# Attention layer: a separate buffer for the query-side normalised input, with earlier splitting and a reordered rotary embedding

A Trainium2 kernel in raw Bass, reviewed for correctness before it was run.

## The reference

~~~python
import jax, jax.numpy as jnp
from jax import lax
import numpy as np
D_MODEL = 1024
BATCH = 1
SEQ = 512
DEPTH = 2
DEC_BATCH = 8
DEC_SEQ = 8
PAST_LEN = 4096
PAGE_SIZE = 128
N_A_LAYERS = DEPTH // 2
N_B_LAYERS = DEPTH - N_A_LAYERS
D_RNN = D_MODEL
RG_BLOCKS = 8
RG_BLOCK_W = D_RNN // RG_BLOCKS
CONV_W = 4
RG_C = 8.0
HEAD_DIM = 64
N_HEADS = D_MODEL // HEAD_DIM
N_KV_HEADS = 4
GROUP = N_HEADS // N_KV_HEADS
WINDOW = 128
ROPE_THETA = 10000.0
N_KEYS = 128
N_EXPERTS = N_KEYS * N_KEYS
PEER_HEADS = 8
PEER_TOPK = 16
D_KEY = 256
PEER_CHUNK = 128
EPS = 1e-6
kernel_name = 'yoco_rglru_swa_sink_peer_step'
def rmsnorm(x, g):
    xf = x.astype(jnp.float32)
    y = xf * lax.rsqrt(jnp.mean(xf * xf, axis=-1, keepdims=True) + EPS)
    return (y * g.astype(jnp.float32)).astype(x.dtype)
def rope(x, pos):
    half = HEAD_DIM // 2
    inv = ROPE_THETA ** (-jnp.arange(half, dtype=jnp.float32) / half)
    ang = pos.astype(jnp.float32)[:, None] * inv[None, :]
    cos = jnp.cos(ang)[:, None, :]
    sin = jnp.sin(ang)[:, None, :]
    xf = x.astype(jnp.float32)
    x1, x2 = xf[..., :half], xf[..., half:]
    return jnp.concatenate([x1 * cos - x2 * sin, x2 * cos + x1 * sin], axis=-1).astype(x.dtype)
def causal_conv(x, buf, w, b):
    xp = jnp.concatenate([buf.astype(x.dtype), x], axis=1)
    t = x.shape[1]
    y = b
    for k in range(CONV_W):
        y = y + w[k] * xp[:, k:k + t]
    return y, xp[:, -(CONV_W - 1):]
def block_diag(x, w, b):
    xb = x.reshape(x.shape[:-1] + (RG_BLOCKS, RG_BLOCK_W))
    return jnp.einsum('btnc,ncd->btnd', xb, w).reshape(x.shape) + b
def rg_lru(x, h0, wa, ba, wx, bx, lam):
    f32 = jnp.float32
    r = jax.nn.sigmoid(block_diag(x, wa, ba).astype(f32))
    i = jax.nn.sigmoid(block_diag(x, wx, bx).astype(f32))
    log_a = -RG_C * r * jax.nn.softplus(-lam.astype(f32))
    a = jnp.exp(log_a)
    mult = jnp.sqrt(-jnp.expm1(2.0 * log_a))
    bterm = mult * i * x.astype(f32)
    bterm = bterm.at[:, 0].add(a[:, 0] * h0.astype(f32))
    def comb(lhs, rhs):
        a1, b1 = lhs
        a2, b2 = rhs
        return a1 * a2, a2 * b1 + b2
    _, h = lax.associative_scan(comb, (a, bterm), axis=1)
    return h.astype(x.dtype), h[:, -1].astype(x.dtype)
def recurrent_block(xn, conv_buf, h0, w_in, conv_w, conv_b, wa, ba, wx, bx, lam, w_out):
    proj = xn @ w_in
    gate = jax.nn.gelu(proj[..., :D_RNN], approximate=True)
    xc, new_buf = causal_conv(proj[..., D_RNN:], conv_buf, conv_w, conv_b)
    h, h_last = rg_lru(xc, h0, wa, ba, wx, bx, lam)
    return (h * gate) @ w_out, new_buf, h_last
def sink_softmax(s, mask, sink):
    s = jnp.where(mask, s, -jnp.inf)
    m = jnp.maximum(jnp.max(s, axis=-1, keepdims=True), sink)
    p = jnp.exp(s - m)
    return p / (jnp.sum(p, axis=-1, keepdims=True) + jnp.exp(sink - m))
def swa_prompt(q, k, v, sinks):
    b, t = q.shape[:2]
    c = WINDOW
    nb = t // c
    scale = HEAD_DIM ** -0.5
    qb = q.reshape(b, nb, c, N_KV_HEADS, GROUP, HEAD_DIM)
    pad = jnp.zeros((b, c, N_KV_HEADS, HEAD_DIM), k.dtype)
    kblk = jnp.concatenate([pad, k], axis=1).reshape(b, nb + 1, c, N_KV_HEADS, HEAD_DIM)
    vblk = jnp.concatenate([pad, v], axis=1).reshape(b, nb + 1, c, N_KV_HEADS, HEAD_DIM)
    kb = jnp.concatenate([kblk[:, :-1], kblk[:, 1:]], axis=2)
    vb = jnp.concatenate([vblk[:, :-1], vblk[:, 1:]], axis=2)
    blk = jnp.arange(nb)[:, None, None]
    qpos = blk * c + jnp.arange(c)[None, :, None]
    kpos = (blk - 1) * c + jnp.arange(2 * c)[None, None, :]
    mask = (kpos >= 0) & (kpos <= qpos) & (qpos - kpos < WINDOW)
    s = jnp.einsum('bnqkgd,bnskd->bnkgqs', qb, kb).astype(jnp.float32) * scale
    sink = sinks.astype(jnp.float32).reshape(N_KV_HEADS, GROUP, 1, 1)
    p = sink_softmax(s, mask[None, :, None, None], sink)
    o = jnp.einsum('bnkgqs,bnskd->bnqkgd', p.astype(v.dtype), vb)
    return o.reshape(b, t, N_HEADS * HEAD_DIM)
def swa_sample(q, kall, vall, qpos, kpos, sinks):
    b, nq = q.shape[:2]
    scale = HEAD_DIM ** -0.5
    qg = q.reshape(b, nq, N_KV_HEADS, GROUP, HEAD_DIM)
    mask = (kpos[None, :] <= qpos[:, None]) & (qpos[:, None] - kpos[None, :] < WINDOW)
    s = jnp.einsum('bqkgd,bskd->bkgqs', qg, kall).astype(jnp.float32) * scale
    sink = sinks.astype(jnp.float32).reshape(N_KV_HEADS, GROUP, 1, 1)
    p = sink_softmax(s, mask, sink)
    o = jnp.einsum('bkgqs,bskd->bqkgd', p.astype(vall.dtype), vall)
    return o.reshape(b, nq, N_HEADS * HEAD_DIM)
def peer(xn, wq, subkeys, u, v):
    shp = xn.shape
    xt = xn.reshape(-1, D_MODEL)
    t = xt.shape[0]
    q = (xt @ wq).reshape(t, PEER_HEADS, 2, D_KEY // 2)
    s = jnp.einsum('thpc,pnc->thpn', q, subkeys).astype(jnp.float32)
    sv, si = lax.top_k(s, PEER_TOPK)
    cand = sv[:, :, 0, :, None] + sv[:, :, 1, None, :]
    cv, ci = lax.top_k(cand.reshape(t, PEER_HEADS, PEER_TOPK * PEER_TOPK), PEER_TOPK)
    ia = jnp.take_along_axis(si[:, :, 0], ci // PEER_TOPK, axis=-1)
    ib = jnp.take_along_axis(si[:, :, 1], ci % PEER_TOPK, axis=-1)
    eidx = ia * N_KEYS + ib
    gate = jax.nn.softmax(cv, axis=-1).astype(xt.dtype)
    npad = (-t) % PEER_CHUNK
    nc = (t + npad) // PEER_CHUNK
    xp = jnp.pad(xt, ((0, npad), (0, 0))).reshape(nc, PEER_CHUNK, D_MODEL)
    ep = jnp.pad(eidx, ((0, npad), (0, 0), (0, 0))).reshape(nc, PEER_CHUNK, PEER_HEADS, PEER_TOPK)
    gp = jnp.pad(gate, ((0, npad), (0, 0), (0, 0))).reshape(nc, PEER_CHUNK, PEER_HEADS, PEER_TOPK)
    def chunk(args):
        xc, ec, gc = args
        hc = jax.nn.gelu(jnp.einsum('chkd,cd->chk', u[ec], xc), approximate=False)
        return jnp.einsum('chk,chkd->cd', hc * gc, v[ec])
    out = lax.map(chunk, (xp, ep, gp))
    return out.reshape(-1, D_MODEL)[:t].reshape(shp)
def trunk(x, pos, is_prompt, conv_states, h_states, kbuf, vbuf, w):
    b, t = x.shape[:2]
    new_conv, new_h = [], []
    k_new = v_new = None
    kall = vall = kpos = None
    for layer in range(DEPTH):
        if layer < N_A_LAYERS:
            a = layer
            if is_prompt:
                cb = jnp.zeros((b, CONV_W - 1, D_RNN), x.dtype)
                h0 = jnp.zeros((b, D_RNN), x.dtype)
            else:
                cb = conv_states[a]
                h0 = h_states[a]
            y, cb_new, h_last = recurrent_block(
                rmsnorm(x, w['rg_norm'][a]), cb, h0, w['rg_w_in'][a], w['rg_conv_w'][a],
                w['rg_conv_b'][a], w['rg_wa'][a], w['rg_ba'][a], w['rg_wx'][a], w['rg_bx'][a],
                w['rg_lambda'][a], w['rg_w_out'][a])
            x = x + y
            new_conv.append(cb_new)
            new_h.append(h_last)
        else:
            bi = layer - N_A_LAYERS
            if bi == 0:
                kv = (rmsnorm(x, w['kv_norm']) @ w['w_kv']).reshape(b, t, 2, N_KV_HEADS, HEAD_DIM)
                k = rope(kv[:, :, 0], pos)
                v = kv[:, :, 1]
                if is_prompt:
                    k_new, v_new = k[:, -WINDOW:], v[:, -WINDOW:]
                else:
                    kall = jnp.concatenate([kbuf.astype(k.dtype), k], axis=1)
                    vall = jnp.concatenate([vbuf.astype(v.dtype), v], axis=1)
                    kpos = jnp.concatenate([PAST_LEN - WINDOW + jnp.arange(WINDOW), pos])
                    k_new, v_new = kall[:, -WINDOW:], vall[:, -WINDOW:]
            q = rope((rmsnorm(x, w['attn_norm'][bi]) @ w['w_q'][bi]).reshape(b, t, N_HEADS, HEAD_DIM), pos)
            if is_prompt:
                o = swa_prompt(q, k, v, w['sinks'][bi])
            else:
                o = swa_sample(q, kall, vall, pos, kpos, w['sinks'][bi])
            x = x + o @ w['w_o'][bi]
        x = x + peer(rmsnorm(x, w['ffn_norm'][layer]), w['peer_wq'][layer], w['peer_subkeys'][layer],
                     w['peer_u'][layer], w['peer_v'][layer])
    return rmsnorm(x, w['final_norm']), jnp.stack(new_conv), jnp.stack(new_h), k_new, v_new
def setup_inputs(seed: int = 0) -> dict:
    key = jax.random.key(seed)
    ks = jax.random.split(key, 32)
    f32 = jnp.float32
    def nrm(k, shape, scale):
        return jax.random.normal(k, shape, f32) * scale
    def gain(k, shape):
        return 1.0 + 0.02 * jax.random.normal(k, shape, f32)
    na, nb = N_A_LAYERS, N_B_LAYERS
    a0 = jax.random.uniform(ks[10], (na, D_RNN), f32, 0.9, 0.999)
    return {
        'x_prompt': nrm(ks[0], (BATCH, SEQ, D_MODEL), 1.0),
        'x_sample': nrm(ks[1], (DEC_BATCH, DEC_SEQ, D_MODEL), 1.0),
        'state_conv': nrm(ks[2], (na, DEC_BATCH, CONV_W - 1, D_RNN), 1.0),
        'state_h': nrm(ks[3], (na, DEC_BATCH, D_RNN), 0.5),
        'cache_k': nrm(ks[4], (DEC_BATCH, WINDOW, N_KV_HEADS, HEAD_DIM), 1.0),
        'cache_v': nrm(ks[5], (DEC_BATCH, WINDOW, N_KV_HEADS, HEAD_DIM), 1.0),
        'rg_norm': gain(ks[6], (na, D_MODEL)),
        'rg_w_in': nrm(ks[7], (na, D_MODEL, 2 * D_RNN), D_MODEL ** -0.5),
        'rg_conv_w': nrm(ks[8], (na, CONV_W, D_RNN), CONV_W ** -0.5),
        'rg_conv_b': nrm(ks[9], (na, D_RNN), 0.02),
        'rg_wa': nrm(ks[11], (na, RG_BLOCKS, RG_BLOCK_W, RG_BLOCK_W), RG_BLOCK_W ** -0.5),
        'rg_ba': nrm(ks[12], (na, D_RNN), 0.02),
        'rg_wx': nrm(ks[13], (na, RG_BLOCKS, RG_BLOCK_W, RG_BLOCK_W), RG_BLOCK_W ** -0.5),
        'rg_bx': nrm(ks[14], (na, D_RNN), 0.02),
        'rg_lambda': jnp.log(a0) - jnp.log1p(-a0),
        'rg_w_out': nrm(ks[15], (na, D_RNN, D_MODEL), D_RNN ** -0.5),
        'kv_norm': gain(ks[16], (D_MODEL,)),
        'w_kv': nrm(ks[17], (D_MODEL, 2 * N_KV_HEADS * HEAD_DIM), D_MODEL ** -0.5),
        'attn_norm': gain(ks[18], (nb, D_MODEL)),
        'w_q': nrm(ks[19], (nb, D_MODEL, N_HEADS * HEAD_DIM), D_MODEL ** -0.5),
        'sinks': nrm(ks[20], (nb, N_HEADS), 1.0),
        'w_o': nrm(ks[21], (nb, N_HEADS * HEAD_DIM, D_MODEL), (N_HEADS * HEAD_DIM) ** -0.5),
        'ffn_norm': gain(ks[22], (DEPTH, D_MODEL)),
        'peer_wq': nrm(ks[23], (DEPTH, D_MODEL, PEER_HEADS * D_KEY), D_MODEL ** -0.5),
        'peer_subkeys': nrm(ks[24], (DEPTH, 2, N_KEYS, D_KEY // 2), (D_KEY // 2) ** -0.5),
        'peer_u': nrm(ks[25], (DEPTH, N_EXPERTS, D_MODEL), D_MODEL ** -0.5),
        'peer_v': nrm(ks[26], (DEPTH, N_EXPERTS, D_MODEL), 0.1),
        'final_norm': gain(ks[27], (D_MODEL,)),
    }
def reference(x_prompt, x_sample, state_conv, state_h, cache_k, cache_v,
              rg_norm, rg_w_in, rg_conv_w, rg_conv_b, rg_wa, rg_ba, rg_wx, rg_bx, rg_lambda, rg_w_out,
              kv_norm, w_kv, attn_norm, w_q, sinks, w_o,
              ffn_norm, peer_wq, peer_subkeys, peer_u, peer_v, final_norm):
    w = dict(rg_norm=rg_norm, rg_w_in=rg_w_in, rg_conv_w=rg_conv_w, rg_conv_b=rg_conv_b,
             rg_wa=rg_wa, rg_ba=rg_ba, rg_wx=rg_wx, rg_bx=rg_bx, rg_lambda=rg_lambda,
             rg_w_out=rg_w_out, kv_norm=kv_norm, w_kv=w_kv, attn_norm=attn_norm, w_q=w_q,
             sinks=sinks, w_o=w_o, ffn_norm=ffn_norm, peer_wq=peer_wq,
             peer_subkeys=peer_subkeys, peer_u=peer_u, peer_v=peer_v, final_norm=final_norm)
    pos_p = jnp.arange(x_prompt.shape[1])
    y_prompt, conv_p, h_p, k_p, v_p = trunk(x_prompt, pos_p, True, None, None, None, None, w)
    pos_s = PAST_LEN + jnp.arange(x_sample.shape[1])
    y_sample, conv_s, h_s, k_s, v_s = trunk(x_sample, pos_s, False, state_conv, state_h,
                                            cache_k, cache_v, w)
    return (y_prompt, y_sample, conv_p, h_p, k_p, v_p, conv_s, h_s, k_s, v_s)
_drawn_inputs = setup_inputs
def setup_inputs(seed=0):
    import zlib
    import numpy as np
    out = dict(_drawn_inputs(seed))
    spreads = {}
    factors = {'rg_ba': 8.0,
     'rg_bx': 7.859,
     'kv_norm': 2.856,
     'attn_norm': 8.0,
     'sinks': 12.006,
     'ffn_norm': 5.47,
     'final_norm': 9.624}
    for name, (base, spread) in spreads.items():
        noise = np.random.default_rng([zlib.crc32(name.encode()), seed]).standard_normal(out[name].shape)
        drawn = base * np.exp(spread * noise) if base else spread * noise
        out[name] = __import__('jax').numpy.asarray(drawn.astype(out[name].dtype))
    for name, factor in factors.items():
        out[name] = (out[name] * factor).astype(out[name].dtype)
    return out
~~~

## The kernel before

This version passed the check below.

Parts that the change does not touch are left out, as marked.

~~~python
from contextlib import ExitStack
import concourse.bass as bass
from concourse import mybir
F32 = mybir.dt.float32
F32R = mybir.dt.float32r
U32 = mybir.dt.uint32
ALU = mybir.AluOpType
ACT = mybir.ActivationFunctionType
X = mybir.AxisListType.X
P = 128
D = 1024
NC = D // P
TP, NB, TS = 512, 8, 8
T = TP + NB * TS
H2 = T // 2
TT = -(-T // P)
CW = 4
NH, NKV, HD = 16, 4, 64
GRP = NH // NKV
WIN = 128
NQB = TP // WIN
PH, TOPK = 8, 16
KEYS = 128
DN = 384
ND = DN // P
GB = 32
NGB = DN // GB
NA = KEYS * DN // TP
SMP = NB * TS
S0 = SMP
S1 = P
ROWS = 8
GATH = 2 * (S0 + S1)
EPS = 1e-6
BIG = -3.0e38
PAIR_ROWS = ((0, 1, 16), (1, 3, 8), (4, 4, 4), (8, 8, 1))
PAIRS = sum(n * w for _, n, w in PAIR_ROWS)
C_ID, C_IOTA, C_FOLD = 0, P, 2 * P
C_COS = C_FOLD + SMP
C_SIN = C_COS + T
C_MP = C_SIN + T
C_MS = C_MP + 2 * WIN
C_N = C_MS + WIN + TS
(N_RG, N_F0, N_KV, N_AT, N_F1, N_FIN) = (NC * i for i in range(6))
P_CW = 6 * NC
P_CB = P_CW + CW * NC
P_BA = P_CB + NC
P_BX = P_BA + NC
P_LAM = P_BX + NC
P_H0 = P_LAM + NC
P_SINK = P_H0 + NC * NB
P_SKS = P_SINK + NH
P_SK = P_SKS + 1
P_N = P_SK + 4 * KEYS
W_IN, W_A, W_X, W_OUT, W_PQ0, W_K, W_Q, W_O, W_PQ1, W_N = 0, 9, 11, 18, 26, 42, 44, 52, 60, 76
D_IN, D_A, D_X, D_OUT, D_PQ0, D_K, D_Q, D_O, D_PQ1, D_N = 0, 9, 18, 32, 40, 56, 58, 66, 74, 90
W_GATE = (8, 10, 12, 13, 14, 15, 16, 17)
D_GATE = (8, 17, 26, 27, 28, 29, 30, 31)
LATE_GATES = 5
# ... lines 60 to 67 left out
OUTS = 2
SQ = (0, NC, 2 * NC, 3 * NC + 1, 4 * NC + 1)
ORDER = (4, 5, 6, 7, 2, 3, 0, 1)
FOLD_BEHIND = 3
def chunk_added(i):
    return i + 1 + (i >= FOLD_BEHIND)
SUMMED = NC - 3
SUM_AT = {1: 0, 3: 1}
# ... lines 76 to 80 left out
EXP_S, EXP_T = 12, (22, 34, 56)
TURN_T = (32, 53, 68)
GROUP0, GROUPS_PER_TILE = 58.5, 1.5
HEAD_START = 5
SCR = 4
EARLY, LATE = (0, 1, 3), 2
HOTS = 24
GE = 8
PHID0_AT, PHID1_AT = 64, 4
KEPT = 8
DOTS_UP = 202
ROWS_V, PACE_U = 117, 55
EARLY_V = (123, 124, 125, 126)
GATES_AT = 126
# ... lines 95 to 98 left out
UNITS = NQB * NKV
S_ITEM = 4
EXP_AT, SUM_AT_UNIT, TURN_AT, MIX_AT, KEEP_AT = 3, 4, 5, 8, 12
PRS = 4
# ... lines 103 to 120 left out
PER_LAYER = {
# ... lines 122 to 148 left out
SB_LO, SB_HI = 16512, 229344
def decoder(nc, xin, consts, params, wts, wv, stconv, kcT, kc, vc, uT, u, v,
            yT, convP, hOut, kNew, vNewP, vNewS, kKeep, vKeep, convS, gate_dram, s_dram):
    with ExitStack() as ctx:
        sems = {}
        def sem(name):
            if name not in sems:
                sems[name] = ctx.enter_context(nc.semaphore(name))
            return sems[name]
        ps = ctx.enter_context(nc.psum_tensor("ps", [P, 8, 512], F32))
        base = Span(nc, SB_LO, SB_HI)
        xT = base.take("xT", [P, NC, T])
        cst = base.take("cst", [P, C_COS])
        prm = base.take("prm", [P, P_N])
        rq = base.take("rq", [P, T // 4])
# ... lines 164 to 174 left out
        x_at = base.at
        xh = base.take("xh", [P, NC, T], F32R)
        xl = base.take("xl", [P, NC, T], F32R)
        xn_at = base.at
        xn = base.take("xn", [P, NC, T])
        free_at = base.at
        ident = cst[:, C_ID:C_ID + P]
# ... lines 182 to 189 left out
        out_at = st.at
        xc = st.take("xc", [P, NC, T])
        outR = Span(nc, out_at, st.at).take("outR", [P, OUTS, NC, P])
        outL = Span(nc, out_at, st.at).take("outL", [P, OUTS, NC, P], F32R)
        rg = st.take("rg", [P, NC, T])
        ig = st.take("ig", [P, NC, T])
        sp = st.take("sp", [P, 4, NC])
        ah0 = st.take("ah0", [P, NC, NB])
        outH = st.take("outH", [P, OUTS, NC, P], F32R)
        st = Span(nc, x_at, xn_at)
        vnew = st.take("vnew", [TS, NB, NKV * HD])
        kc_sb = st.take("kc_sb", [HD, NB, NKV, WIN])
        vc_sb = st.take("vc_sb", [P, NB, NKV * HD])
        st = Span(nc, free_at, SB_HI)
        atc = st.take("atc", [P, C_N - C_COS])
        qR = st.take("qR", [P, NC, T])
        kR = st.take("kR", [P, NKV, T])
        qS = st.take("qS", [HD, NB, NH, TS])
        vtok = st.take("vtok", [P, TT, NKV * HD])
        rot_at = st.at
        rot = st.take("rot", [P, 2, T])
        rc = st.take("rc", [P, 2, T])
        wv_at = st.at
        wv_sb = st.take("wv_sb", [P, NC, NKV * HD])
        st = Span(nc, rot_at, wv_at)
        pss = st.take("pss", [P, NB, WIN + TS])
        pssT = st.take("pssT", [P, NB, P])
        st = Span(nc, wv_at, SB_HI)
        pssN = st.take("pssN", [TS, NB, P])
        prT = st.take("prT", [P, 2, 2 * GRP, P])
        pr_at = st.at
        pr = st.take("pr", [P, PRS, GRP, 2 * WIN])
        rinv = Span(nc, pr_at, SB_HI).take("rinv", [P, T])
        sm = st.take("sm", [P, PRS, 6, NB])
        smS = st.take("smS", [P, 6, NB])
        st = Span(nc, free_at, SB_HI)
        rowsB = st.take("rowsB", [P, ROWS // 2, D])
# ... lines 227 to 269 left out
        def tile_low(m):
            return low2[:, m % 8] if m >= KEYS and m % 8 < 4 else low[:, m % 4]
        def halves(lo):
            return ps[:, lo:lo + 2, 0:H2]
        def two(ap):
            return ap.rearrange("p (h t) -> p h t", h=2)
        def sbank(u):
            return ps[:, 4 * (u % 2):4 * (u % 2) + 2, :]
        def dbank(d):
            return 4 * (D_A <= d < D_A + NC or D_X <= d < D_X + NC) + 2 * (d % 2)
        def wide(b):
# ... lines 281 to 284 left out
        SCS, TURN, IOTA = 6, 6, 7
        FOLD = ORDER[0]
        OUT, OUTS_B = 6, 7
        SUM, RINV, WARM = 6, 4, 7
# ... lines 289 to 295 left out
        def _(spq):
# ... lines 297 to 299 left out
            def load_weights(lo, hi):
                for w in range(lo, hi):
# ... lines 302 to 307 left out
                    if w - 2 in (W_A, W_X):
                        spq.wait_ge(sem("tile_done"), tiles_made(w - 2))
                    elif w >= 2:
                        spq.wait_ge(sem("w_split"), splits_made(w - 2 - OUTS * (0 <= w - W_OUT - OUTS < 2)))
                    spq.dma_start(raw[:, w % 2], wts[stored_at(w)]).then_inc(sem(f"w_loaded{w % 2}"), 16)
            def experts(l):
# ... lines 314 to 325 left out
                for m in range(KEYS):
                    if m < 2:
                        spq.wait_ge(sem("w_split"), splits_made(w_end - 2 + m))
                    elif m < 4:
                        spq.wait_ge(sem("tile_done"), d_end - 3 + m)
                    else:
                        spq.wait_ge(sem("mm_done"), after("mm_done", l, m - 3))
# ... lines 333 to 358 left out
            load_weights(0, 3)
            spq.dma_start(cst[:, :], consts[:, 0:C_COS]).then_inc(sem("consts_loaded"), 16)
            load_weights(3, W_PQ0)
            load_weights(W_PQ0, W_K)
# ... lines 363 to 372 left out
            spq.wait_ge(sem("row_used"), after("row_used", 0, GATH))
            spq.dma_start(atc[:, :], consts[:, C_COS:C_N]).then_inc(sem("atc_loaded"), 16)
            spq.wait_ge(sem("mm_done"), after("mm_done", 0, 2 * KEYS))
            spq.dma_start(wv_sb[:, :, :], wv).then_inc(sem("wv_loaded"), 16)
# ... lines 377 to 382 left out
            load_weights(W_Q + 2, W_O + 2)
            spq.wait_ge(sem("tile_done"), D_O)
            for b in range(NB):
                spq.dma_start(vnew[:, b], vtok[b * TS:(b + 1) * TS, NQB]).then_inc(sem("vnew_loaded"), 16)
# ... lines 387 to 390 left out
            for c in range(0, NC, 2):
                spq.wait_ge(sem("y_ready"), c + 2)
                spq.dma_start(yT[:, c:c + 2], xn[:, c:c + 2]).then_inc(sem("out_done"), 16)
            spq.wait_ge(sem("states_out"), 48)
            spq.wait_ge(sem("out_done"), 16 * (3 + NC // 2))
        @block.gpsimd
        def _(pool):
# ... lines 398 to 413 left out
            def gate_output(f):
# ... lines 415 to 418 left out
                pool.wait_ge(sem("scanned"), f + 1)
                pool.tensor_tensor(xn[:, f], rg[:, f], gate[:, f], ALU.mult).then_inc(sem("x_whole"), 1)
            def split_weights(lo, hi):
                for w in range(lo, hi):
# ... lines 423 to 450 left out
                    if W_OUT + OUTS <= w < W_OUT + OUTS + 2:
                        pool.wait_ge(sem("tile_done"), tiles_made(w - 2 - OUTS))
                    elif n >= 2:
                        pool.wait_ge(sem("tile_done"), tiles_made(w - 2))
                    pool.tensor_copy(high[:, w % 2], raw[:, w % 2]).then_inc(sem("wh_ready"), 1)
                    pool.wait_ge(sem("wh_ready"), n + 1 - (2 * PH if w >= W_K else 0))
# ... lines 457 to 489 left out
        def _(act):
            def square(s):
                if s > 1:
                    act.activation(eps[:, 1:2], eps[:, 0:1], ACT.Sqrt)
                if s in (2, 4):
                    l = s // 2 - 1
                    act.wait_ge(sem("row_used"), after("row_used", l, GATH))
                    for i, c in enumerate(ORDER):
                        if i == FOLD_BEHIND:
                            act.wait_ge(sem("y_added"), after("y_added", l, i + 1))
                            act.activation(xn[:, :, TP:T], xT[:, :, TP:T], ACT.Square).then_inc(sem("sq_ready"), 1)
                        act.wait_ge(sem("y_added"), after("y_added", l, chunk_added(i)))
                        act.activation(xn[:, c, 0:TP], xT[:, c, 0:TP], ACT.Square).then_inc(sem("sq_ready"), 1)
                    act.wait_ge(sem("sum_done"), s + 1)
                    act.activation(rq[:, :], ps[:, SUM, 0:T // 4], ACT.Sqrt, bias=eps[:, 0:1]).then_inc(sem("rms_ready"), 1)
                    return
                for c in range(NC):
                    if s:
                        act.wait_ge(sem("d_free"), (D_OUT, D_O)[s // 3] + c + 1)
                    elif c % 4 == 0:
                        act.wait_ge(sem(f"x_loaded{c // 4}"), 16)
                    act.activation(xn[:, c], xT[:, c], ACT.Square).then_inc(sem("sq_ready"), 1)
                    if s and c >= NC - 2:
                        high_weight(s // 3, c - NC + 2)
                if not s:
                    act.wait_ge(sem("ones_ready"), 1)
                    act.activation(eps[:, 1:2], eps[:, 0:1], ACT.Sqrt)
                    act.wait_ge(sem("params_loaded"), 16)
                act.wait_ge(sem("sum_done"), s + 1)
                act.activation(rq[:, :], ps[:, SUM, 0:T // 4], ACT.Sqrt, bias=eps[:, 0:1]).then_inc(sem("rms_ready"), 1)
            def high_weight(l, f):
                w = (W_PQ0, W_PQ1)[l] + f
                act.wait_ge(sem(f"w_loaded{w % 2}"), 16 * loads_made(w))
                act.wait_ge(sem("tile_done"), tiles_made(w - 2))
                act.activation(high[:, w % 2], raw[:, w % 2], ACT.Copy).then_inc(sem("qh_ready"), 1)
            def split_x(k):
                for c in range(NC):
                    act.wait_ge(sem("x_whole"), k * NC + c + 1)
                    act.activation(xh[:, c], xn[:, c], ACT.Copy).then_inc(sem("xh_ready"), 1)
            def rg_lru():
                square(0)
                act.activation(sp[:, 0], prm[:, P_LAM:P_LAM + NC], ACT.Exp, scale=-1.0
                               ).then_inc(sem("softplus_step"), 1)
                split_x(X_IN)
                act.wait_ge(sem("softplus_step"), 2)
                act.activation(sp[:, 2], sp[:, 1], ACT.Ln).then_inc(sem("softplus_step"), 1)
                act.wait_ge(sem("pad_ready"), 1)
                act.wait_ge(sem("st_loaded"), 16)
                for f in range(NC):
                    d = D_IN + f
                    b = dbank(d)
                    act.wait_ge(sem("tile_done"), d + 1)
                    act.activation(xpre[:, f, CW - 1:CW - 1 + H2], ps[:, b, 0:H2], ACT.Copy)
                    act.activation(xpre[:, f, CW - 1 + H2:CW - 1 + TP], ps[:, b + 1, 0:TP - H2], ACT.Copy
                                   ).then_inc(sem("pre_copied"), 1)
                    act.activation(xpreS[:, f, :, CW - 1:],
                                   ps[:, b + 1, TP - H2:H2].rearrange("p (b s) -> p b s", b=NB),
                                   ACT.Copy).then_inc(sem("d_free"), 1)
                def take_gate(f):
                    act.wait_ge(sem("tile_done"), D_GATE[f] + 1)
                    act.activation(two(gate[:, f]), halves(dbank(D_GATE[f])), ACT.Copy).then_inc(sem("d_free"), 1)
                def gelu_gate(f):
                    act.wait_ge(sem("d_free"), D_GATE[f] + 1)
                    act.activation(gate[:, f], gate[:, f], ACT.Gelu_apprx_tanh).then_inc(sem("gate_ready"), 1)
                def gelu_late_gate(f):
                    act.wait_ge(sem("tile_done"), D_GATE[f] + 1)
                    act.activation(two(gate[:, f]), halves(dbank(D_GATE[f])), ACT.Gelu_apprx_tanh
                                   ).then_inc(sem("d_free"), 1)
                for k, (d0, dst, bias) in enumerate(((D_A, rg, P_BA), (D_X, ig, P_BX))):
                    take_gate(k)
                    for f in range(NC):
                        act.wait_ge(sem("tile_done"), d0 + f + 1)
                        act.activation(two(dst[:, f]), halves(dbank(d0 + f)), ACT.Sigmoid,
                                       bias=prm[:, bias + f:bias + f + 1]).then_inc(sem("d_free"), 1)
                act.wait_ge(sem("d_free"), D_X + NC)
# ... lines 565 to 585 left out
            def queries(l):
                d0 = (D_PQ0, D_PQ1)[l]
                def copy_scores(j):
# ... lines 589 to 592 left out
                    act.activation(sc[:, j % SCR].rearrange("p t k -> p (t k)"), ps[:, 4 + j % 2, 0:n], ACT.Copy)
                    act.activation(scL[:, j], ps[:, 4 + j % 2, n:], ACT.Copy).then_inc(sem("sc_copied"), 1)
                for f in range(2 * PH):
                    act.wait_ge(sem("tile_done"), d0 + f + 1)
                    if f + 2 < 2 * PH:
                        high_weight(l, f + 2)
                    else:
                        high_tile(l, f + 2 - 2 * PH)
                    if f >= 6:
                        act.wait_ge(sem("sc_done"), after("sc_done", l, f - 5))
                        act.wait_ge(sem("ss_done"), after("ss_done", l, (f - 6) // 4 + 1))
                    act.activation(two(qT[:, f % 6]), halves(dbank(d0 + f)), ACT.Copy).then_inc(sem("d_free"), 1)
                    if f:
                        copy_scores(f - 1)
                high_tile(l, 2)
                copy_scores(2 * PH - 1)
            def high_tile(l, m):
# ... lines 610 to 615 left out
                elif m:
                    act.wait_ge(sem("tile_done"), (D_K, D_N)[l] - 2 + m)
                act.activation(high[:, (m + 2) % 3], tile_raw(m), ACT.Copy).then_inc(sem("hi_ready"), 1)
            def hidden(l):
                def store_pair(p):
# ... lines 621 to 623 left out
                def copy_slots(t):
                    act.wait_ge(sem("turned"), after("turned", l, t + 1))
                    act.activation(slotT[:, :, t * P:(t + 1) * P],
                                   ps[:, TURN, 0:3 * P].rearrange("p (a t) -> p a t", a=3),
                                   ACT.Copy).then_inc(sem("slot_ready"), 1)
                def weigh_ones(g):
                    act.wait_ge(sem("ones_made"), after("ones_made", l, g + 1))
# ... lines 631 to 634 left out
                def copy_gates(g):
# ... lines 636 to 639 left out
                    act.activation(gblk[:, b % 2, :, g * 4 % GB:g * 4 % GB + 4],
                                   ps[:, 2 + g % 2, :].rearrange("p (t k) -> p k t", t=4),
                                   ACT.Copy).then_inc(sem("g_copied"), 1)
                def hand_over_gates():
                    act.activation(gt[:, 0, NGB - 1].rearrange("p (n t) -> p n t", t=GB),
# ... lines 645 to 687 left out
            def high_hidden(l, n):
# ... lines 689 to 691 left out
                if n == 0:
                    act.activation(hh[:, 0, DN:TP], ident, ACT.Copy, scale=0.0)
                act.activation(hh[:, n % 3, 0:DN], sring[:, n // 2 % 4, n % 2], ACT.Copy
                               ).then_inc(sem("hh_ready"), 1)
            def output(l):
# ... lines 697 to 701 left out
                    if n == PHID1_AT:
                        act.wait_ge(sem("row_used"), after("row_used", l, S0 + S1))
                        act.activation(phid[:, S0:], phid[:, S0:], ACT.Gelu).then_inc(sem("phid_ready"), 1)
            def rope_shift(first_tile, n):
                for f in range(n):
                    d = first_tile + f
                    act.wait_ge(sem("tile_done"), d + 1)
                    if d - D_K >= 2:
                        act.wait_ge(sem("roped"), d - D_K - 1)
                    for q in range(4):
                        src = 32 * (q ^ 1)
                        ins = act.activation(two(rot[32 * q:32 * q + 32, d % 2]),
                                             ps[src:src + 32, dbank(d):dbank(d) + 2, 0:H2], ACT.Copy)
                    ins.then_inc(sem("rot_ready"), 1)
            def attention():
                split_x(X_KV)
                act.activation(two(rinv[:, :]), halves(RINV), ACT.Copy).then_inc(sem("rinv_kept"), 1)
                rope_shift(D_K, 2)
                act.wait_ge(sem("v_done"), 1)
                act.activation(vtok[:, 0:4].rearrange("p (b t) n -> p b (t n)", b=2), ps[:, 4:6, :], ACT.Copy)
                act.activation(vtok[0:NB * TS, 4], ps[0:NB * TS, 6, 0:NKV * HD], ACT.Copy
                               ).then_inc(sem("v_ready"), 1)
                act.wait_ge(sem("tile_done"), D_Q)
                split_x(X_AT)
                rope_shift(D_Q, NC)
                def exps(u):
                    p, m = pr[:, u % PRS], sm[:, u % PRS]
                    act.wait_ge(sem("pmax"), item_of(u) + 1)
                    for g in range(GRP):
                        act.activation(p[:, g], p[:, g], ACT.Exp, bias=m[:, 1, g:g + 1],
                                       accum_out=m[:, 2, g:g + 1])
                    act.activation(m[:, 3, 0:GRP], m[:, 3, 0:GRP], ACT.Exp).then_inc(sem("pexp"), 1)
                exps(0)
                exps(1)
                for u in range(UNITS):
                    act.wait_ge(sem("pturn"), u + 1)
                    if u >= 2:
                        act.wait_ge(sem("p_out"), u - 1)
                    act.activation(prT[:, u % 2].rearrange("p (b j) k -> p b (j k)", b=2), ps[:, 2:4, :],
                                   ACT.Copy).then_inc(sem("prT_ready"), 1)
                    if u + 2 < UNITS:
                        exps(u + 2)
# ... lines 744 to 747 left out
                    if u == TURN_AT:
                        act.wait_ge(sem("sturn"), 1)
                        act.activation(pssT[:, :, :].rearrange("p (b j) k -> p b (j k)", b=2), ps[:, 2:4, :],
                                       ACT.Copy).then_inc(sem("pssT_ready"), 1)
                    if u == TURN_AT + 1:
                        act.wait_ge(sem("sturn"), 2)
                        act.activation(pssN[:, :, :].rearrange("p (b j) k -> p b (j k)", b=2), ps[0:TS, 2:4, :],
                                       ACT.Copy).then_inc(sem("pssT_ready"), 1)
                split_x(X_O)
            rg_lru()
            for l in range(2):
# ... lines 759 to 761 left out
                square((1, 3)[l])
                split_x((X_F0, X_F1)[l])
                queries(l)
                hidden(l)
                output(l)
            square(4)
        @block.vector
        def _(dve):
            chain = Chain(dve, sem("dve_chain"))
            def add_squares(s, c):
                dve.wait_ge(sem("sq_ready"), SQ[s] + c + 1)
                if c > 1:
                    dve.wait_ge(sem("sq_added"), SUMMED * SUM_AT[s] + c - 1)
                dve.tensor_tensor(xn[:, 0], xn[:, 0], xn[:, c], ALU.add).then_inc(sem("sq_added"), 1)
            def norm_stats(s):
                dve.wait_ge(sem("rms_ready"), s + 1)
                dve.reciprocal(rq[:, :], rq[:, :]).then_inc(sem("rq_ready"), 1)
                dve.wait_ge(sem("rinv_ready"), s + 1)
            def low_half(k, c):
                dve.wait_ge(sem("xh_ready"), k * NC + c + 1)
                dve.tensor_tensor(xl[:, c], xn[:, c], xh[:, c].bitcast(F32), ALU.subtract
                                  ).then_inc(sem("xl_ready"), 1)
            def norm_apply(off, k, lag=2, inv=None):
                inv = halves(RINV) if inv is None else two(inv)
                for c in range(NC + lag):
                    if c < NC:
                        dve.scalar_tensor_tensor(two(xn[:, c]), two(xT[:, c]), prm[:, off + c:off + c + 1],
                                                 inv, ALU.mult, ALU.mult
                                                 ).then_inc(sem("x_whole" if k is not None else "y_ready"), 1)
                    if k is not None and c >= lag:
                        low_half(k, c - lag)
            def add_residual(d0, s):
                for f in range(NC):
                    dve.wait_ge(sem("tile_done"), d0 + f + 1)
                    dve.tensor_tensor(two(xT[:, f]), two(xT[:, f]), halves(dbank(d0 + f)), ALU.add
                                      ).then_inc(sem("d_free"), 1)
                    if 2 <= f < SUMMED + 2:
                        add_squares(s, f - 1)
            def rg_lru():
                dve.wait_ge(sem("params_loaded"), 16)
                norm_stats(0)
                norm_apply(N_RG, X_IN)
                dve.wait_ge(sem("softplus_step"), 1)
                dve.tensor_scalar(sp[:, 1], sp[:, 0], 1.0, None, ALU.add).then_inc(sem("softplus_step"), 1)
                dve.wait_ge(sem("softplus_step"), 3)
                chain.did(dve.tensor_scalar(sp[:, 1], sp[:, 1], -1.0, None, ALU.add))
                chain.settle()
                chain.did(dve.tensor_scalar(sp[:, 3], sp[:, 1], 0.0, None, ALU.is_equal))
                chain.settle()
                chain.did(dve.tensor_tensor(sp[:, 1], sp[:, 1], sp[:, 3], ALU.add))
# ... lines 812 to 929 left out
            def experts(l):
                rows_done = 0
                def dots(n):
                    nonlocal rows_done
                    for k in range(rows_done, min(rows_done + n, GATH)):
# ... lines 935 to 950 left out
                        elif c in (0, S0):
                            dve.tensor_scalar(acc[c >= S0], row.rearrange("p (c d) -> p c d", d=P), phid[:, c:c + 1],
                                              None, ALU.mult).then_inc(sem("row_used"), 1)
                        else:
                            dve.wait_ge(sem("row_used"), after("row_used", l, k))
# ... lines 956 to 959 left out
                def by_head(ap):
                    return ap.rearrange("p (h k) -> p h k", k=TOPK)
                def best_pairs(svt, sit, nh, g, ex, ia, ib, free=None, between=None):
                    c, c2 = cand[:, 0:nh, 0:PAIRS], cand2[:, 0:nh, 0:PAIRS]
                    s4 = svt.rearrange("p (h a) k -> p h a k", a=2)
# ... lines 965 to 1150 left out
                for i, c in enumerate(ORDER):
                    if i == FOLD_BEHIND:
                        dve.wait_ge(sem("fold_done"), l + 1)
                        dve.tensor_tensor(xT[:, :, TP:T], xT[:, :, TP:T],
                                          ps[:, FOLD, :].rearrange("p (c t) -> p c t", c=NC), ALU.add
                                          ).then_inc(sem("y_added"), 1)
                    if i < NC - 1:
                        dve.wait_ge(sem("y_done"), after("y_done", l, i + 1))
                    else:
                        dve.wait_ge(sem("mm_done"), after("mm_done", l, 2 * KEYS))
                    dve.tensor_tensor(xT[:, c, 0:TP], xT[:, c, 0:TP], ps[:, c, :], ALU.add
                                      ).then_inc(sem("y_added"), 1)
                dve.wait_ge(sem("y_added"), after("y_added", l, NC + 1))
                dve.memset(mark[:, :], 0.0).then_inc(sem("x_ready"), 1)
            def rope(d0, n):
                for f in range(n):
                    d = d0 + f
                    r = d % 2
                    dve.wait_ge(sem("rot_ready"), d - D_K + 1)
                    chain.did(dve.tensor_tensor(rot[:, r], rot[:, r], atc[:, C_SIN - C_COS:C_SIN - C_COS + T], ALU.mult))
                    dve.tensor_tensor(two(rc[:, r]), halves(dbank(d)), two(atc[:, 0:T]), ALU.mult
                                      ).then_inc(sem("d_free"), 1)
                    chain.settle()
                    dve.wait_ge(sem("d_free"), d + 1)
                    if d0 == D_K:
                        for e in range(2):
                            rows = slice(e * HD, (e + 1) * HD)
                            for at in range(2):
                                ins = dve.tensor_tensor(kR[at * HD:(at + 1) * HD, 2 * f + e], rc[rows, r], rot[rows, r],
                                                        ALU.add)
                                if (e, at) != (1, 1):
                                    chain.did(ins)
                    else:
                        ins = dve.tensor_tensor(qR[:, f], rc[:, r], rot[:, r], ALU.add)
                    ins.then_inc(sem("roped"), 1)
            def attention():
                dve.wait_ge(sem("atc_loaded"), 16)
                norm_stats(2)
                norm_apply(N_KV, X_KV)
                rope(D_K, 2)
                dve.wait_ge(sem("roped"), 2)
                dve.wait_ge(sem("tile_done"), D_Q)
                dve.wait_ge(sem("v_done"), 1)
                dve.memset(mark[:, :], 0.0).then_inc(sem("k_ready"), 2)
                dve.wait_ge(sem("rinv_kept"), 1)
                norm_apply(N_AT, X_AT, inv=rinv[:, :])
                rope(D_Q, NC)
                ob = xn
                dve.wait_ge(sem("tile_done"), D_O)
                def scale_max(k, u):
                    n, kv = divmod(u, NKV)
                    p, m = pr[:, u % PRS], sm[:, u % PRS]
                    lo = 0 if n else WIN
                    dve.wait_ge(sem("p_scores"), k + 1)
                    if u >= PRS:
                        dve.wait_ge(sem("pturn"), u - PRS + 1)
                    for j in range(GRP):
                        e, g = divmod(j, 2)
                        s0 = P_SINK + kv * GRP + 2 * g + e
                        chain.did(dve.tensor_tensor_reduce(
                            p[:, j, lo:], sbank(k)[:, e, g * 2 * WIN + lo:(g + 1) * 2 * WIN],
                            atc[:, C_MP - C_COS + lo:C_MP - C_COS + 2 * WIN], HD ** -0.5, prm[:, s0:s0 + 1],
                            ALU.add, ALU.max, accum_out=m[:, 0, j:j + 1]))
                    if not n:
# ... lines 1215 to 1217 left out
                    def pairs(i):
                        return m[:, i, 0:GRP].rearrange("p (e g) -> p e g", e=2)
                    chain.did(dve.tensor_scalar(m[:, 1, 0:GRP], m[:, 0, 0:GRP], -1.0, None, ALU.mult))
                    chain.settle()
                    dve.tensor_tensor(pairs(3), sk, pairs(0), ALU.subtract).then_inc(sem("pmax"), 1)
# ... lines 1223 to 1237 left out
                def sample_scale(k, h):
                    dve.wait_ge(sem("p_scores"), k + 1)
                    chain.did(dve.scalar_tensor_tensor(
                        pss[:, 4 * h:4 * h + 4],
                        sbank(k).rearrange("p b (j k) -> p (b j) k", j=2)[:, :, 0:WIN + TS], HD ** -0.5,
                        atc[:, C_MS - C_COS:C_MS - C_COS + WIN + TS].unsqueeze(1).broadcast_to([P, NB // 2, WIN + TS]),
                        ALU.mult, ALU.add))
                    chain.settle()
# ... lines 1246 to 1326 left out
        def _(pe):
            def keep_warm(n, bank):
                for _ in range(n):
                    pe.matmul(ps[:, bank, :], ones[:, :], prm[:, P_SK:P_SK + 4 * KEYS], start=True, stop=True)
# ... lines 1331 to 1354 left out
            def sum_squares(s):
# ... lines 1356 to 1368 left out
                spread(s)
            def project_tile(w, d, xk=None):
                pe.wait_ge(sem("w_split"), splits_made(w))
                if d >= 2:
                    pe.wait_ge(sem("d_free"), d - 1)
                a, b = high[:, w % 2], low[:, 2 + w % 2]
                for c in range(NC):
                    if xk is not None:
                        pe.wait_ge(sem("xl_ready"), xk * NC + c + 1)
                    for j, (m, x) in enumerate(((a, xh), (a, xl), (b, xh))):
                        for h in range(2):
                            ins = pe.matmul(ps[:, dbank(d) + h, 0:H2], m[:, c], x[:, c, h * H2:(h + 1) * H2],
                                            start=(c == 0 and j == 0), stop=(c == NC - 1 and j == 2))
                ins.then_inc(sem("tile_done"), 1)
            def project(w0, d0, n, k):
                for f in range(n):
                    project_tile(w0 + f, d0 + f, None if f else k)
            def rg_gates(w, d0):
                pe.wait_ge(sem(f"w_loaded{w % 2}"), 16 * loads_made(w))
                for f in range(NC):
# ... lines 1389 to 1391 left out
                    for h in range(2):
                        ins = pe.matmul(ps[:, dbank(d) + h, 0:H2], raw[:, w % 2, f],
                                        xc[:, f, h * H2:(h + 1) * H2], start=True, stop=True)
                    ins.then_inc(sem("tile_done"), 1)
            def inputs():
                project(W_IN, D_IN, NC, X_IN)
# ... lines 1398 to 1403 left out
            def outputs():
# ... lines 1405 to 1407 left out
                for c in range(NC):
                    pe.wait_ge(sem("xl_ready"), X_OUT * NC + c + 1)
                    for f in range(OUTS):
# ... lines 1411 to 1415 left out
                        if c == NC - 1:
                            ins.then_inc(sem("tile_done"), 1)
                for f in range(OUTS, NC):
                    project_tile(W_OUT + f, D_OUT + f)
            def experts(l):
# ... lines 1421 to 1513 left out
                def residual():
# ... lines 1515 to 1517 left out
                    for c in range(NC):
                        for q in range(4):
                            pe.matmul(quarter(SUM, q, TP // 4, T // 4), ones[:, 0:32],
                                      xn[:, c, TP + q * SMP // 4:TP + (q + 1) * SMP // 4],
                                      start=(c == 0), stop=(c == NC - 1))
                    for i, c in enumerate(ORDER):
                        pe.wait_ge(sem("sq_ready"), SQ[s] + chunk_added(i))
                        for q in range(4):
                            ins = pe.matmul(quarter(SUM, q, 0, TP // 4), ones[:, 0:32],
                                            xn[:, c, q * TP // 4:(q + 1) * TP // 4], start=(i == 0), stop=(i == NC - 1))
                    ins.then_inc(sem("sum_done"), 1)
                    spread(s)
# ... lines 1530 to 1532 left out
                for f in range(2 * PH):
                    project_tile(w0 + f, d0 + f, None if f else (X_F0, X_F1)[l])
                    if f:
                        scores(f - 1)
# ... lines 1537 to 1544 left out
                    up(m)
                    if m in TURN_T:
                        turn(TURN_T.index(m))
                    for g in groups_of(m):
                        gates(g)
                for n in range(KEYS):
                    down(n)
                residual()
            def attention():
                project(W_K, D_K, 2, X_KV)
                pe.wait_ge(sem("wv_loaded"), 16)
                pe.wait_ge(sem("rinv_kept"), 1)
                for t in range(TT):
                    m = min(P, T - t * P)
                    for c in range(NC):
                        ins = pe.matmul(ps[0:m, 4 + t // 2, (t % 2) * 256:(t % 2 + 1) * 256],
                                        xn[:, c, t * P:t * P + m], wv_sb[:, c], start=(c == 0), stop=(c == NC - 1))
                ins.then_inc(sem("v_done"), 1)
                keep_warm(2, WARM)
                project(W_Q, D_Q, NC, X_AT)
                pe.wait_ge(sem("v_ready"), 1)
                def scores(k, u):
                    n, kv = divmod(u, NKV)
                    ks = max(0, n - 1) * WIN
                    lo = 0 if n else WIN
                    if u < NKV:
                        pe.wait_ge(sem("roped"), 2 + (NC - 1 if u < NKV - 1 else NC))
                    for g in range(2):
                        for e in range(2):
                            ins = pe.matmul(sbank(k)[:, e, g * 256 + lo:(g + 1) * 256],
                                            qR[e * HD:(e + 1) * HD, 2 * kv + g, n * WIN:(n + 1) * WIN],
                                            kR[e * HD:(e + 1) * HD, kv, ks:(n + 1) * WIN], start=True, stop=True)
                    return ins
                def sample_scores(k, h):
                    if h == 0:
                        pe.wait_ge(sem("qS_ready"), 1)
                        pe.wait_ge(sem("kc_loaded"), 16)
# ... lines 1582 to 1667 left out
def _shape_constants():
# ... lines 1669 to 1674 left out
    pos = np.concatenate([np.arange(TP), np.tile(4096 + np.arange(TS), NB)]).astype(np.float32)
    ang = (inv[:, None] * pos[None, :]).astype(np.float32).astype(np.float64)
    cos, sin = np.cos(ang), np.sin(ang)
    c[:, C_COS:C_COS + T] = np.tile(cos, (4, 1))
# ... lines 1679 to 1686 left out
    c[:, C_FOLD:C_FOLD + SMP] = np.tile(np.eye(SMP), (2, 1))
    return c
def kernel(**inputs):
# ... lines 1690 to 1733 left out
    args = [nc.dram_tensor(k, x.shape, _mybir.dt.from_np(x.dtype), kind="ExternalInput").ap()
            for k, x in arrays.items()]
    args += [nc.dram_tensor(k, s, f32, kind="ExternalOutput").ap() for k, s in outs.items()]
    args.append(nc.dram_tensor("gate_dram", (2, NGB, P, KEYS * GB), f32, kind="Internal").ap())
    args.append(nc.dram_tensor("s_dram", (2, NA, P, TP), f32, kind="Internal").ap())
# ... lines 1739 to 1751 left out
~~~

## The change

The query input of the attention layer gets its own buffer `xa`, so the vector engine can normalise it while the tensor engine is still reading `xn` for the V projection. The scalar engine then splits `xa` before it evacuates V, so the query projection can follow V with no idle gap and the `keep_warm` filler can go. In `rope`, the cosine product reads PSUM as soon as the tile is finished, without waiting for the scalar engine's shifted copy. Only the sine product waits for `rot_ready`, and it now releases the tile.

~~~diff
--- before.py
+++ after.py
@@ -204,8 +204,9 @@
         atc = st.take("atc", [P, C_N - C_COS])
         qR = st.take("qR", [P, NC, T])
         kR = st.take("kR", [P, NKV, T])
         qS = st.take("qS", [HD, NB, NH, TS])
+        xa = st.take("xa", [P, NC, T])
         vtok = st.take("vtok", [P, TT, NKV * HD])
         rot_at = st.at
         rot = st.take("rot", [P, 2, T])
         rc = st.take("rc", [P, 2, T])
@@ -521,12 +522,12 @@
                 w = (W_PQ0, W_PQ1)[l] + f
                 act.wait_ge(sem(f"w_loaded{w % 2}"), 16 * loads_made(w))
                 act.wait_ge(sem("tile_done"), tiles_made(w - 2))
                 act.activation(high[:, w % 2], raw[:, w % 2], ACT.Copy).then_inc(sem("qh_ready"), 1)
-            def split_x(k):
+            def split_x(k, x=xn):
                 for c in range(NC):
                     act.wait_ge(sem("x_whole"), k * NC + c + 1)
-                    act.activation(xh[:, c], xn[:, c], ACT.Copy).then_inc(sem("xh_ready"), 1)
+                    act.activation(xh[:, c], x[:, c], ACT.Copy).then_inc(sem("xh_ready"), 1)
             def rg_lru():
                 square(0)
                 act.activation(sp[:, 0], prm[:, P_LAM:P_LAM + NC], ACT.Exp, scale=-1.0
                                ).then_inc(sem("softplus_step"), 1)
@@ -716,14 +717,14 @@
             def attention():
                 split_x(X_KV)
                 act.activation(two(rinv[:, :]), halves(RINV), ACT.Copy).then_inc(sem("rinv_kept"), 1)
                 rope_shift(D_K, 2)
+                act.wait_ge(sem("tile_done"), D_Q)
+                split_x(X_AT, xa)
                 act.wait_ge(sem("v_done"), 1)
                 act.activation(vtok[:, 0:4].rearrange("p (b t) n -> p b (t n)", b=2), ps[:, 4:6, :], ACT.Copy)
                 act.activation(vtok[0:NB * TS, 4], ps[0:NB * TS, 6, 0:NKV * HD], ACT.Copy
                                ).then_inc(sem("v_ready"), 1)
-                act.wait_ge(sem("tile_done"), D_Q)
-                split_x(X_AT)
                 rope_shift(D_Q, NC)
                 def exps(u):
                     p, m = pr[:, u % PRS], sm[:, u % PRS]
                     act.wait_ge(sem("pmax"), item_of(u) + 1)
@@ -776,21 +777,21 @@
             def norm_stats(s):
                 dve.wait_ge(sem("rms_ready"), s + 1)
                 dve.reciprocal(rq[:, :], rq[:, :]).then_inc(sem("rq_ready"), 1)
                 dve.wait_ge(sem("rinv_ready"), s + 1)
-            def low_half(k, c):
+            def low_half(k, c, xn=xn):
                 dve.wait_ge(sem("xh_ready"), k * NC + c + 1)
                 dve.tensor_tensor(xl[:, c], xn[:, c], xh[:, c].bitcast(F32), ALU.subtract
                                   ).then_inc(sem("xl_ready"), 1)
-            def norm_apply(off, k, lag=2, inv=None):
+            def norm_apply(off, k, lag=2, inv=None, xn=xn):
                 inv = halves(RINV) if inv is None else two(inv)
                 for c in range(NC + lag):
                     if c < NC:
                         dve.scalar_tensor_tensor(two(xn[:, c]), two(xT[:, c]), prm[:, off + c:off + c + 1],
                                                  inv, ALU.mult, ALU.mult
                                                  ).then_inc(sem("x_whole" if k is not None else "y_ready"), 1)
                     if k is not None and c >= lag:
-                        low_half(k, c - lag)
+                        low_half(k, c - lag, xn)
             def add_residual(d0, s):
                 for f in range(NC):
                     dve.wait_ge(sem("tile_done"), d0 + f + 1)
                     dve.tensor_tensor(two(xT[:, f]), two(xT[:, f]), halves(dbank(d0 + f)), ALU.add
@@ -1165,11 +1166,12 @@
             def rope(d0, n):
                 for f in range(n):
                     d = d0 + f
                     r = d % 2
+                    dve.wait_ge(sem("tile_done"), d + 1)
+                    chain.did(dve.tensor_tensor(two(rc[:, r]), halves(dbank(d)), two(atc[:, 0:T]), ALU.mult))
                     dve.wait_ge(sem("rot_ready"), d - D_K + 1)
-                    chain.did(dve.tensor_tensor(rot[:, r], rot[:, r], atc[:, C_SIN - C_COS:C_SIN - C_COS + T], ALU.mult))
-                    dve.tensor_tensor(two(rc[:, r]), halves(dbank(d)), two(atc[:, 0:T]), ALU.mult
+                    dve.tensor_tensor(rot[:, r], rot[:, r], atc[:, C_SIN - C_COS:C_SIN - C_COS + T], ALU.mult
                                       ).then_inc(sem("d_free"), 1)
                     chain.settle()
                     dve.wait_ge(sem("d_free"), d + 1)
                     if d0 == D_K:
@@ -1188,13 +1190,11 @@
                 norm_stats(2)
                 norm_apply(N_KV, X_KV)
                 rope(D_K, 2)
                 dve.wait_ge(sem("roped"), 2)
-                dve.wait_ge(sem("tile_done"), D_Q)
-                dve.wait_ge(sem("v_done"), 1)
                 dve.memset(mark[:, :], 0.0).then_inc(sem("k_ready"), 2)
                 dve.wait_ge(sem("rinv_kept"), 1)
-                norm_apply(N_AT, X_AT, inv=rinv[:, :])
+                norm_apply(N_AT, X_AT, inv=rinv[:, :], xn=xa)
                 rope(D_Q, NC)
                 ob = xn
                 dve.wait_ge(sem("tile_done"), D_O)
                 def scale_max(k, u):
@@ -1559,9 +1559,8 @@
                     for c in range(NC):
                         ins = pe.matmul(ps[0:m, 4 + t // 2, (t % 2) * 256:(t % 2 + 1) * 256],
                                         xn[:, c, t * P:t * P + m], wv_sb[:, c], start=(c == 0), stop=(c == NC - 1))
                 ins.then_inc(sem("v_done"), 1)
-                keep_warm(2, WARM)
                 project(W_Q, D_Q, NC, X_AT)
                 pe.wait_ge(sem("v_ready"), 1)
                 def scores(k, u):
                     n, kv = divmod(u, NKV)
~~~

## The check

The check is the build for the chip, then a run in the instruction-level simulator with its race detector on. The run must end, and the outputs must be finite and agree with the reference within bounds. The ways it can end:

A. it passes
B. a data race: two accesses to the same memory (SBUF, PSUM or DRAM) that nothing orders, a PSUM bank conflict among them
C. a semaphore race: a wait that different increments can meet, or an increment or clear that is not ordered with a wait and can change what the wait sees
D. deadlock or hang: instructions wait on each other for ever, whether the build finds the cycle, the simulator stops, or the run times out
E. NaN or inf turns up in an output or on the way
F. wrong values: finite, but they differ from the reference by more than the check allows
G. a read of memory that was never written or still holds another tile's data, or an access out of bounds
H. the build refuses the kernel: no space, an operand or instruction that the hardware rules do not allow, or a check of the builder such as low-precision accumulation
I. the chip stops the program with an error

## The review, before the run

**SBUF space.** `xa` is 8·576·4 = 18432 bytes. From `free_at`, the attention layout now comes to about 100.3 KB: 70688 bytes up to `wv_at`, then 29632 for `pssN`, `prT`, `pr`, `sm` and `smS`. The recurrent phase seems to need about 101.6 KB from the same start, if `gate`, `xpre` and `xpreS` sit in that span. It probably fits, but the base allocations are not all shown. `pss` and `pssT` need 8448 of the 9216 bytes of `rot` and `rc`.

**Moved buffers.** `vtok`, `rot`, `rc`, `wv_sb` and `pr` move up by 18432 bytes and overlay other expert buffers. The `wv_sb` load still waits for `after("mm_done", 0, 2 * KEYS)`, when the expert matmuls are over. The hidden expert layout leaves a small doubt, as do the stores that read `vtok`.

**`xh` and `xl`.** The K tiles 56 and 57 read both. The scalar engine still has `act.wait_ge(sem("tile_done"), D_Q)` before `split_x(X_AT, xa)`. `low_half` waits for `xh_ready`, so its overwrite of `xl` is also after tile 57. Safe.

**`xa` and `xn`.** `xa` is written by the vector engine, copied after `x_whole`, and read again after `xh_ready`. `xn` keeps the KV input for V and is next written as `ob`, after `tile_done >= D_O`, which the tensor engine signals after V. Safe.

**`rinv`.** It starts 12288 bytes past `wv_at`, beyond the 8192 of `wv_sb`, and is guarded by `rinv_kept`. Safe.

**Deadlock.** `split_x(X_AT)` needs `x_whole`, which needs `rope(D_K, 2)`, which needs `rot_ready` from the earlier `rope_shift(D_K, 2)`. V needs only `rinv_kept` and `wv_loaded`. No cycle. Dropping the `v_done` wait before `k_ready` does not affect `kR`.

**`rc` reuse.** `rc[:, r]` is now written before the `rot_ready` wait that used to imply that the adds of tile f−2 were done. In the query loop, the self-waits of trip f−1 on `dve_chain` and `d_free` cover instructions issued after those adds. With in-order completion on one engine this holds.

**`d_free`.** It now rides on the sine product, which reads no PSUM. The PSUM reader is the preceding cosine product on the same engine, so in-order completion covers the release to the tensor engine.

**PSUM in `rope`: least trust.** After `tile_done` reaches d+1, the scalar engine runs the four copies in `rope_shift`, reading `ps[src:src + 32, dbank(d):dbank(d) + 2, 0:H2]`. Together they cover all four quadrants of both banks. Formerly the vector engine waited for `rot_ready`, hence for the last of those copies, before it touched the tile.

Now it does `dve.wait_ge(sem("tile_done"), d + 1)` and at once reads `halves(dbank(d))` on all 128 partitions. For tile 58, `dbank` is 0, so both engines read banks 0 and 1. For tile 59 both read banks 2 and 3. Both are released by the same `tile_done` increment, and nothing orders one against the other. The `rot_ready` wait comes only after the cosine product is issued.

Both accesses are reads, so the values do not conflict in the ordinary sense. The Trainium skill's PSUM page, however, says that two engines on the same bank and quadrant at once collide, scalar reads against vector reads included. The chip does not arbitrate. The first exposed tile is 56 in `rope(D_K, 2)`, and the eight query tiles repeat the pattern. A detector that checks PSUM by bank should report it. The remaining chance of a pass is mostly that it ignores read against read.

**Numerics.** Operands and formulas are unchanged. Removing `keep_warm(2, WARM)` drops only scratch writes to bank 7.

A 0.27, B 0.61, C 0.02, D 0.02, E 0.01, F 0.02, G 0.01, H 0.03, I 0.01

Forecast: B

## The result

The version failed with a data race.

~~~text
PsumBankConflict: PSUM bank conflict (core 0): Activation READ(ps) and the earlier DVE READ(ps) both use PSUM bank 0, partitions 32-63, and nothing orders them: the earlier instruction is DVE instruction #1912 and engine Activation is only synchronized with DVE instructions through #1911. Two engines may not access one 2048-byte PSUM bank within the same 32-partition quadrant at the same time, reads included and whether or not their bytes overlap (here partitions 0-127 on DVE and 32-63 on Activation): the bank is one single-ported RAM per partition and the hardware does not arbitrate. On trn2 the NEFF runs to completion and NRT reports TRAINIUM_NC_ERROR_TYPE_PSUM_COLLISION (NRT_EXEC_COMPLETED_WITH_ERR, code 1004), a colliding read can return corrupted data and a colliding Activation or DVE write is mostly dropped; measured for every pairing of a PE write, an Activation read or write and a DVE read or write in one block, clean across quadrants and across banks. Order the two with a semaphore wait, or put them on different banks. (neuron-cc's scheduler fences such pairs, in a pass concourse does not run; Tile serializes the accesses to each PSUM bank.)
Prior Instruction I-14587 : DVE TensorTensor wait:S[tile_done]>=57 out=[dt.float32@rc_88_set:[[1152, 128], [1, 576]]] in=[dt.float32@ps_set:[[4096, 128], [512, 2], [1, 288]], dt.float32@atc_81_set:[[1544, 128], [1, 576]]] op=AluOpType.mult  update:S[dve_chain]++1
Current Instruction I-8312 : ACT Activation wait:S[tile_done]>=57 out=[dt.float32@rot_87_set:[[1152, 32], [1, 576]]] in=[dt.float32@ps_set+131072:[[4096, 32], [512, 2], [1, 288]], 0, 1, 0] func=ActivationFunctionType.Copy 
~~~

## The repair

A later version passed the same check. Against the failing version:

~~~diff
--- before.py
+++ after.py
@@ -1161,22 +1161,21 @@
                         dve.wait_ge(sem("mm_done"), after("mm_done", l, 2 * KEYS))
                     dve.tensor_tensor(xT[:, c, 0:TP], xT[:, c, 0:TP], ps[:, c, :], ALU.add
                                       ).then_inc(sem("y_added"), 1)
                 dve.wait_ge(sem("y_added"), after("y_added", l, NC + 1))
                 dve.memset(mark[:, :], 0.0).then_inc(sem("x_ready"), 1)
             def rope(d0, n):
                 for f in range(n):
                     d = d0 + f
                     r = d % 2
-                    dve.wait_ge(sem("tile_done"), d + 1)
-                    chain.did(dve.tensor_tensor(two(rc[:, r]), halves(dbank(d)), two(atc[:, 0:T]), ALU.mult))
                     dve.wait_ge(sem("rot_ready"), d - D_K + 1)
-                    dve.tensor_tensor(rot[:, r], rot[:, r], atc[:, C_SIN - C_COS:C_SIN - C_COS + T], ALU.mult
+                    chain.did(dve.tensor_tensor(rot[:, r], rot[:, r], atc[:, C_SIN - C_COS:C_SIN - C_COS + T], ALU.mult))
+                    dve.tensor_tensor(two(rc[:, r]), halves(dbank(d)), two(atc[:, 0:T]), ALU.mult
                                       ).then_inc(sem("d_free"), 1)
                     chain.settle()
                     dve.wait_ge(sem("d_free"), d + 1)
                     if d0 == D_K:
                         for e in range(2):
                             rows = slice(e * HD, (e + 1) * HD)
                             for at in range(2):
                                 ins = dve.tensor_tensor(kR[at * HD:(at + 1) * HD, 2 * f + e], rc[rows, r], rot[rows, r],
                                                         ALU.add)
~~~

## Why

The fault is in `rope`. The change moved the cosine product ahead of the wait for the scalar engine:

`dve.wait_ge(sem("tile_done"), d + 1)`
`chain.did(dve.tensor_tensor(two(rc[:, r]), halves(dbank(d)), two(atc[:, 0:T]), ALU.mult))`

The wait for `rot_ready` now comes only after that product. On the scalar engine `rope_shift` is unchanged. It waits for `tile_done` at `d + 1` and then copies from `ps[src:src + 32, dbank(d):dbank(d) + 2, 0:H2]` in four quadrant steps. One increment of `tile_done` therefore releases both engines onto the same two banks, and nothing orders one against the other.

The message fits the first trip of `rope(D_K, 2)`. `D_K` is 56, so at `f = 0` both sides wait for `tile_done` to reach 57, as printed for both instructions. `dbank(56)` is 0: 56 lies in neither the `D_A` nor the `D_X` range, and it is even.

The vector instruction reads `ps` from offset 0 with `[4096, 128], [512, 2], [1, 288]`, which is banks 0 and 1 on all 128 partitions, and it writes `rc`. The scalar instruction reads from offset 131072. Divided by the row of 4096 elements that is partition 32, which matches `src = 32 * (q ^ 1)` at `q = 0`, the first of the four copies. The tool names bank 0 and partitions 32-63 accordingly.

The scalar engine is known to be synchronised with the vector engine only through #1911, one instruction before the cosine product, #1912. That fits the code: tile 56 waits for every `xl_ready` of the KV input, and the last `low_half` of `norm_apply` stands just before `rope`.

Before the change the vector engine waited for `rot_ready` first. The last of the four copies raises it, so all the scalar reads of the tile preceded the vector read.

The repair restores that order in `rope` and touches nothing else:

- `rot_ready` is waited for at the head of the trip.
- The sine product follows, then the cosine product, which carries `d_free` again.
- The separate `tile_done` wait goes. It is implied, because the scalar engine waits for the same count before the copies that raise `rot_ready`.

The line that cures the fault is the `rot_ready` wait standing ahead of the PSUM read. It is a real semaphore order between the two engines, so it does more than silence the check. The price is the intended overlap, since the cosine product again starts only after the shifted copy.

Where the increment of `d_free` sits has no bearing on the reported conflict.

The repair leaves the rest of the change in place: the buffer `xa`, the earlier `split_x(X_AT, xa)`, the dropped `tile_done` and `v_done` waits before `k_ready`, and the removed `keep_warm(2, WARM)`. That version passed, so those parts were not at fault.

Some things stay open. The message names one conflict, so the same pattern in the second key tile and in the eight query tiles follows from the code but is not run. Nor do the runs show whether `d_free` on the sine product, or the earlier write of `rc`, would have been accepted alone.

## On a chip

Yes, if the two reads overlap in time, which is likely because one semaphore value releases both. The Trainium skill's PSUM page reports that a scalar read against a vector read on one bank and quadrant raises `PSUM_COLLISION`, that the run ends with status 1004, and that colliding readers mostly get wrong data. No chip run of this kernel is shown.

## The review in hindsight

The review was right in letter and in cause. The step that decided it was asking what the old `rot_ready` wait had ordered besides the data in `rot`: "Formerly the vector engine waited for `rot_ready`, hence for the last of those copies, before it touched the tile."

It then saw that both engines are released by the same `tile_done` increment. It worked out the banks with `dbank` and named tile 56 as the first exposed, which is the tile in the message. It did not dismiss the pair as harmless for being two reads, but took the bank rule from the PSUM page.

Its worked examples were tiles 58 and 59, with tile 56 named as exposed after them, but the arithmetic is the same. Its main reservation, that the detector might ignore read against read, is settled by the tool's words "reads included". Its findings of safety on `xa`, `rinv`, `xh` and the dropped `v_done` wait agree with the later version, which keeps those parts and passed. Its findings on `rc` reuse and `d_free` were not tested by the later version, since the repair undid both.

## What to carry to other kernels

When a wait is moved past an instruction to gain overlap, list every access it ordered, not only the buffer it is named for. A wait for another engine's result may also be what keeps that engine's PSUM reads apart from your own. Two consumers on different engines, released by one semaphore value onto one PSUM bank and quadrant with nothing else to order them, conflict even if both only read, so one must wait for the other or they must use different banks or quadrants.
